# A change to a kernel

A Trainium2 kernel in raw Bass. Each change is traced through the code before it is run; then its result is given, and at the end why.

## The inputs

From the reference program:

~~~python
D_MODEL = 1024
BATCH = 1
SEQ = 256
DEPTH = 2
EPS = 1e-6
A_GROUPS = 4
A_GROUP_DIM = 128
A_CHUNK = 128
A_WIDTH = A_GROUPS * A_GROUP_DIM
B_WINDOWS = (2, 4, 8, 16)
B_GROUPS = 4
B_GROUP_DIM = 128
B_WIDTH = B_GROUPS * B_GROUP_DIM
C_HEADS = 8
C_HEAD = 64
C_WIDTH = C_HEADS * C_HEAD
C_DECAY_LORA = 64
C_AAA_LORA = 64
C_GATE_LORA = 128
C_LORA = C_DECAY_LORA + C_AAA_LORA + C_GATE_LORA
C_PROJ = 3 * C_WIDTH + C_LORA
C_GN_EPS = 64e-5
D_HEADS = 8
D_HEAD = 64
D_WIDTH = D_HEADS * D_HEAD
D_GROUPS = 2
D_STATE = 128
D_CONV = 4
D_CHUNK = 128
D_CONV_DIM = D_WIDTH + 2 * D_GROUPS * D_STATE
N_BRANCH = 4
BRANCH_WIDTH = 512
IN_SPLITS = (2 * A_WIDTH, B_WIDTH, C_PROJ, D_WIDTH, D_CONV_DIM, D_HEADS, N_BRANCH * D_MODEL)
IN_DIM = sum(IN_SPLITS)
D_FF = 3584
N_EXPERTS = 8
TOP_K = 2
N_DENSE = (DEPTH + 1) // 2
N_MOE = DEPTH // 2
kernel_name = 'hybrid_gated_4mixer_moe_trunk'
F32 = jnp.float32
~~~

The reference program's inputs, by name, type and shape:

~~~text
x: float32 [1, 256, 1024]
norm_mix_g: float32 [2, 1024]
w_in: float32 [2, 1024, 8968]
a_ln_g: float32 [2, 512]
a_ln_b: float32 [2, 512]
a_w_s: float32 [2, 4, 128, 128]
a_b_s: float32 [2, 4, 128]
b_w_pool: float32 [2, 4, 128, 128]
b_scale: float32 [2, 512]
c_mix: float32 [2, 1792]
c_w0: float32 [2, 512]
c_w2: float32 [2, 64, 512]
c_a0: float32 [2, 512]
c_a2: float32 [2, 64, 512]
c_g2: float32 [2, 128, 512]
c_k_k: float32 [2, 512]
c_k_a: float32 [2, 512]
c_r_k: float32 [2, 8, 64]
c_ln_g: float32 [2, 512]
c_ln_b: float32 [2, 512]
d_conv_w: float32 [2, 4, 1024]
d_conv_b: float32 [2, 1024]
d_dt_bias: float32 [2, 8]
d_a_log: float32 [2, 8]
d_skip: float32 [2, 8]
d_norm_g: float32 [2, 512]
w_branch: float32 [2, 4, 512, 1024]
w_out: float32 [2, 1024, 1024]
norm_ffn_g: float32 [2, 1024]
ffn_w_gate: float32 [1, 1024, 3584]
ffn_w_up: float32 [1, 1024, 3584]
ffn_w_down: float32 [1, 3584, 1024]
moe_router: float32 [1, 1024, 8]
moe_w_gate: float32 [1, 8, 1024, 3584]
moe_w_up: float32 [1, 8, 1024, 3584]
moe_w_down: float32 [1, 8, 3584, 1024]
norm_final_g: float32 [1024]
~~~

## The kernel

This version passes the check below. Parts that the changes do not touch are left out, as marked.

~~~python
from contextlib import ExitStack
import concourse.bass as bass
from concourse import mybir
F32 = mybir.dt.float32
F32R = mybir.dt.float32r
ALU = mybir.AluOpType
ACT = mybir.ActivationFunctionType
AX_X = mybir.AxisListType.X
P = 128
T = 256
D = 1024
DT = D // P
L = 2
NCH = T // P
FF = 3584
FT = FF // P
E = 8
# ... lines 18 to 21 left out
CAP = 96
# ... lines 23 to 77 left out
SW, _n = {}, 0
for _name, _k in SW_LIST:
    SW[_name] = _n
    _n += _k
NSW = _n
NREP = 3 * 512
M_USES = ([("norm1", 0), ("dt", 1), ("cb", 2), ("xt0", 3), ("xt1", 0), ("bt", 1), ("dtT", 2)]
# ... lines 85 to 116 left out
M_PLAN, M_TOTAL = bank_plan(M_USES)
# ... lines 118 to 123 left out
def trunk(nc, x_in, stream, pp_in, cc_in, sw_in, rep_in, out):
    with ExitStack() as ctx:
        def sb(name, shape):
            return ctx.enter_context(nc.sbuf_tensor(name, shape, F32))
        def sem(name):
            return ctx.enter_context(nc.semaphore(name))
# ... lines 130 to 139 left out
        sw = sb("sw", [P, NSW])
# ... lines 141 to 143 left out
        small = sb("small", [P, 256])
# ... lines 145 to 149 left out
        gbank = [ctx.enter_context(nc.psum_tensor(f"g{i}", [P, 512], F32)) for i in range(4)]
        mbank = [ctx.enter_context(nc.psum_tensor(f"m{i}", [P, 512], F32)) for i in range(4)]
        def area(at, n):
            return arena[:, at:at + n]
        def tiles(at, n, w=T):
            return area(at, n * w).rearrange("p (n t) -> p n t", n=n)
        def const(name, n=P):
            return cc[:, CC[name]:CC[name] + n]
        def par(l, name, j=0, rows=P):
# ... lines 159 to 168 left out
        ident, ones, heads = const("ident"), const("ones"), const("heads")
# ... lines 170 to 231 left out
        sq = tiles(13928, DT)
# ... lines 233 to 241 left out
        xg = tiles(18024, DT)
# ... lines 243 to 245 left out
        htok_high = part("htok_high", 22120, [NCH, D])
        htok_low = part("htok_low", 27752, [NCH, D])
        hg_high = part("hg_high", 26216, [DT, 2 * CAP])
        hg_low = part("hg_low", 29800, [DT, 2 * CAP])
# ... lines 250 to 253 left out
        hid_tok = area(10496, 1024)[0:CAP].rearrange("p (b f) -> p b f", b=2)
        put_r = part("put_r", 13312, [NCH, 2 * CAP])
        put = put_r[:, :, :].bitcast(F32)
        back = part("back", 14144, [T])[0:CAP, :]
        ytok_high = part("ytok_high", 14400, [D])[0:CAP, :]
        ytok_low = part("ytok_low", 11520, [D])[0:CAP, :]
        tok_scale, tok_rms, slot_scale = small[:, 44:46], small[:, 46:48], small[0:CAP, 48:50]
        restart = small[:, 64:80]
        comb_tok = small[:, 82:100].rearrange("p (c e) -> p c e", c=NCH)
        place_tok = small[:, 100:118].rearrange("p (c e) -> p c e", c=NCH)
# ... lines 264 to 266 left out
        m_filled = [sem(f"m_filled{i}") for i in range(4)]
        m_drained = [sem(f"m_drained{i}") for i in range(4)]
# ... lines 269 to 275 left out
        sq_ready = sem("sq_ready")
# ... lines 277 to 285 left out
        v_seq = sem("v_seq")
# ... lines 287 to 289 left out
        S = {n: sem(n) for n in (
# ... lines 291 to 294 left out
            "s0_ready cent osq yc_ready gated b_done logits_top probs comb_ready xg_ready scale_ready chosen_ready htok_high_ready htok_low_ready slot_ready back_turned y_low_out rows_in rows_ready rows_turned crow_filled h_again "
            "out_ready counted htok_done flag_ready put_ready back_ready "
            "later_ready sc_later_ready by_head_ready spread_ready sr_ready vr_ready reset_ready y_high_ready y_low_ready mg_high_ready mg_low_ready y_half hg_filled weights_filled hg_high_ready hg_ready silu_tok hid_ready hid_turned eu_high_ready eu_ready y_ready zeroed back_filled back_drained h_split h_split_high gu_part").split()}
        flag = ctx.enter_context(nc.sbuf_tensor("flag", [P, 2], mybir.dt.int32))
        def filled(eng, l, stage):
            bank, n = M_PLAN[stage]
            eng.wait_ge(m_filled[bank], l * M_TOTAL[bank] + n)
        def m_free(eng, l, stage):
            bank, n = M_PLAN[stage]
            if l * M_TOTAL[bank] + n > 1:
                eng.wait_ge(m_drained[bank], l * M_TOTAL[bank] + n - 1)
        def m_done(eng, l, stage):
            bank, n = M_PLAN[stage]
            eng.wait_ge(m_drained[bank], l * M_TOTAL[bank] + n)
# ... lines 309 to 312 left out
        def g_done(eng, l, unit):
            bank, n = G_PLAN[unit]
            eng.wait_ge(g_drained[bank], l * G_TOTAL[bank] + n)
        def mb(stage):
# ... lines 317 to 322 stand in the diff
            c = chunk0(l)
            if unit == ("v", 0):
                unit = ("v", 1)
            if unit in Z_UNITS:
# ... lines 327 to 348 left out
        class Count:
            def __init__(self, eng, own):
                self.eng, self.own, self.n = eng, own, {}
            def add(self, ins, s):
                ins.then_inc(s, 1)
                self.n[id(s)] = self.n.get(id(s), 0) + 1
            def step(self, ins, s=None):
                s = s or self.own
                self.add(ins, s)
                self.eng.wait_ge(s, self.n[id(s)])
        block = ctx.enter_context(nc.Block())
        @block.sync
        def _(sp):
            first = CC["ident"]
            sp.dma_start(cc[:, 0:first], cc_in[:, 0:first]).then_inc(consts_in, 16)
# ... lines 364 to 366 left out
            for s in range(RING):
                sp.dma_start(ring[:, s, :], stream[s]).then_inc(landed[s], 16)
                if s == 1:
                    sp.dma_start(sw[:, :], sw_in[0]).then_inc(layer_in, 16)
                    sp.dma_start(cc[:, first:N_KEPT], cc_in[:, first:N_KEPT]).then_inc(all_consts_in, 16)
# ... lines 372 to 382 left out
            sp.wait_ge(S["flag_ready"], 1)
# ... lines 384 to 391 left out
        def _(pe):
            pe.wait_ge(consts_in, 16)
            def mm(o, a, b, start=True, stop=True):
                return pe.matmul(o, a, b, start=start, stop=stop, skip_group_check=True)
# ... lines 396 to 402 left out
            def fill(l, stage, last):
                last.then_inc(m_filled[M_PLAN[stage][0]], 1)
# ... lines 405 to 547 left out
            def mixer_c(l):
# ... lines 549 to 574 left out
                for c in range(NCH):
# ... lines 576 to 697 left out
                    fill(l, f"O{c}", last)
                    if c == 0:
                        m_done(pe, l, "kt")
                        m_done(pe, l, "nt")
                        m_free(pe, l, "S")
                        for src, to in ((0, cv[:, 0, :]), (1, ub)):
                            for hd in range(H):
                                one = slice(hd * 64, (hd + 1) * 64)
                                last = mm(mb("S")[half(hd), (hd // 2) * 64:(hd // 2 + 1) * 64], kbt[:, src, one], to[:, one], src == 0 and hd < 2, src == 1)
                        fill(l, "S", last)
# ... lines 708 to 742 left out
            def merge(l):
                merge_quarters(l, SIDE_END, 12 * STEPS)
                for i, b in ((0, 0), (1, 0), (0, 1), (1, 1), (2, 0), (2, 1), (3, 0), (3, 1)):
# ... lines 746 to 755 left out
                    last.then_inc(chunks_used if b else half_used, 1)
                    if l == 1 and (i, b) == (2, 1):
                        routed(0)
                        routed(1)
                    if l == 1 and (i, b) == (3, 0):
# ... lines 761 to 783 stand in the diff
                    pe.wait_ge(g_drained[bank], L * G_TOTAL[bank])
                for c in range(NCH):
                    for j in range(4):
                        last = pe.transpose(gbank[2 * i + c][:, j * P:(j + 1) * P], xg[:, 4 * i + j, c * P:(c + 1) * P], ident)
                    last.then_inc(S["htok_done"], 1)
            def norm_sum(l, stage, n):
                m_free(pe, l, stage)
                for j in range(DT):
                    if j % 2 == 0:
                        pe.wait_ge(sq_ready, 4 * n + j // 2 + 1)
                    last = mm(mb(stage)[:, 0:T], ones, sq[:, j, :], j == 0, j == DT - 1)
                fill(l, stage, last)
            def ffn_split():
                low = [ring_low[:, i, :].rearrange("p (b m) -> p b m", b=BLK) for i in range(RING)]
                high = [w_high[:, i, :].rearrange("p (b m) -> p b m", b=BLK) for i in range(2)]
                for s in range(FT):
# ... lines 800 to 806 left out
                    for k, j in both:
                        if s == 0 and j == 0 and k % 2 == 0:
                            pe.wait_ge(S["h_split"], 4 + k // 2 + 1)
                        last = three(gbank[s % 4][:, j * T:(j + 1) * T], high[s % 2][:, DT * j + k, :],
# ... lines 811 to 839 left out
            def overflowed(e):
                done = e * (2 * GROUPS + 4) + (FT + 4)
                for n in range(N_GU):
# ... lines 843 to 846 left out
                    for k in range(4):
                        for j in range(4):
                            last = mm(gbank[2 * up + j // 2][:, (j % 2) * T:(j % 2 + 1) * T], w[:, k, j, :], h[:, 4 * half_k + k, :],
# ... lines 850 to 857 left out
                                  k == 0 and d % 2 == 0, k == FT - 1)
                    if k % 2:
                        last.then_inc(chunks_used, 1)
            def gather(pair, first=False):
# ... lines 862 to 886 stand in the diff
                for i in (lo, lo + 1):
                    for j in range(2):
                        k = 2 * i + j
                        o = bank[i % 2][:, j * T:(j + 1) * T]
# ... lines 891 to 893 left out
            def experts():
# ... lines 895 to 909 left out
                give_back(2, gbank)
            def expert_pass(at, n, par):
                wl = ring_low[:, (MOE0 + n) % RING, :].rearrange("p (k f) -> p k f", k=4)
                wh = we_high[n % 3][:, :].rearrange("p (k f) -> p k f", k=4)
                pe.wait_ge(low_ready, at(N_FFN, L * NS + N_FFN + n + 1))
                for k in ((0, 2, 1, 3) if n == N_FFN - 1 else range(4)):
                    if n < N_GU:
                        bank = gbank[2 * (n // 4 % 2) + n % 4 // 2]
                        kt, mine = 4 * (n % 2) + k, slice(par * CAP, (par + 1) * CAP)
                        last = three(bank[0:CAP, :], hg_high[:, kt, mine], hg_low[:, kt, mine], wh[:, k, :], wl[:, k, :],
                                     kt == 0, kt == DT - 1)
                    else:
                        kt = 2 * (n - N_GU) + k // 2
                        last = three(mbank[2 + k % 2][0:CAP, :], eu_high[:, kt, :], eu_low[:, kt, :], wh[:, k, :], wl[:, k, :],
# ... lines 924 to 928 left out
            def expert(at, pair_at, par):
                for n in range(LAST_PART):
                    if n < 2 and par == 0:
                        pe.wait_ge(S["hg_ready"], pair_at(4, 2 * n + 2))
                    if n == 2 and par == 0:
                        pe.wait_ge(S["hg_ready"], pair_at(4, 4))
# ... lines 935 to 939 left out
                    if n == 2:
                        pe.wait_ge(S["y_low_out"], at(2, 2))
                        pe.wait_ge(S["back_ready"], at(2, 1))
                        if par == 0:
                            pe.wait_ge(S["slot_ready"], pair_at(1, 1))
# ... lines 945 to 948 left out
                    if n >= 6 and (n - 6) % 4 == 0 and n <= 30:
                        g = (n - 6) // 4
                        pe.wait_ge(S["hid_ready"], at(GROUPS, g + 1))
                        if g == 0:
                            pe.wait_ge(S["back_drained"], at(4, 4))
                            for c in range(NCH):
                                last = pe.transpose(mbank[c][0:CAP, 4 * CAP:4 * CAP + P], put[:, c, par * CAP:(par + 1) * CAP], ident)
# ... lines 956 to 960 left out
                        for j in range(4):
                            last = pe.transpose(mbank[g % 2][:, j * CAP:(j + 1) * CAP], hid_tok[:, g % 2, j * P:(j + 1) * P],
                                                ident[0:CAP, 0:CAP])
# ... lines 964 to 968 left out
                    expert_pass(at, n, par)
            def router():
                routed(3)
                tokens(1)
# ... lines 973 to 984 stand in the diff
                for c in range(NCH):
                    pe.transpose(mbank[0][0:E, c * P:(c + 1) * P], place_tok[:, c, 0:E], ident)
                    last = pe.transpose(mbank[1][0:E, c * P:(c + 1) * P], comb_tok[:, c, 0:E], ident)
                last.then_inc(S["rows_turned"], 1)
                pe.wait_ge(S["rows_in"], 1)
                for c in range(NCH):
                    last = mm(mbank[2][:, c * P:(c + 1) * P], ones[:, 0:P], rstd[:, c * P:(c + 1) * P])
                for e in range(E):
                    last = mm(gbank[e // 2][:, (e % 2) * T:(e % 2 + 1) * T], ident[0:E, e:e + 1].to_broadcast([E, P]), routeT[:, 0, :])
                last.then_inc(S["crow_filled"], 1)
                pe.wait_ge(S["h_again"], 1)
            chosen = rt[:, 0:16].rearrange("p (c e) -> p c e", c=NCH)
            for l in range(L):
# ... lines 998 to 1012 left out
                if l == 0:
                    norm_sum(l, "norm2", 2 * l + 1)
                    pe.wait_ge(h_ready, 2 * DT * l + 2 * DT)
                    for i in range(4):
                        pe.wait_ge(g_drained[i], (l + 1) * G_TOTAL[i])
                        pe.wait_ge(m_drained[i], (l + 1) * M_TOTAL[i])
                    ffn_split()
                else:
                    router()
# ... lines 1022 to 1027 left out
            for j in range(DT):
                if j % 2 == 0:
                    pe.wait_ge(sq_ready, 4 * 2 * L + j // 2 + 1)
                last = mm(mbank[3][:, 0:T], ones, sq_last[:, j, :], j == 0, j == DT - 1)
            last.then_inc(m_filled[0], 1)
        @block.scalar
        def _(act):
# ... lines 1035 to 1039 left out
            def drain(l, stage, ins):
                q.add(ins, m_drained[M_PLAN[stage][0]])
            def norm(x_done, stage_filled, root, sq=sq, total=mbank[0]):
                A(small[:, 63:64], eps, ACT.Sqrt).then_inc(a_seq, 1)
                q.n[id(a_seq)] = q.n.get(id(a_seq), 0) + 1
                for i in range(4):
                    x_done(i)
                    q.add(A(sq[:, 2 * i:2 * i + 2, :], x[:, 2 * i:2 * i + 2, :], ACT.Square), sq_ready)
                stage_filled()
                root(A(rms[:, :], total[:, 0:T], ACT.Sqrt, scale=1.0 / D, bias=eps))
            def evacuate(l, units):
                for unit in units:
                    name, i = unit
                    act.wait_ge(chunks_used, unit_chunk(l, unit) + 1)
                    src = gb(unit)[:, :]
# ... lines 1055 to 1077 left out
            def mixer_d(l):
# ... lines 1079 to 1083 left out
                drain(l, "bt", A(btok[:, :, :], mb("bt")[:, 0:T].rearrange("p (g n) -> p g n", g=2), ACT.Copy))
# ... lines 1085 to 1093 left out
                drain(l, "st", A(st[:, :, :], mb("st")[:, :].rearrange("p (g n) -> p g n", g=2), ACT.Copy))
# ... lines 1095 to 1111 left out
            def mixer_c(l):
# ... lines 1113 to 1129 left out
                for i in range(2):
                    filled(act, l, f"cg{i}")
                    drain(l, f"cg{i}", A(gg[:, 2 * i:2 * i + 2, :], mb(f"cg{i}")[:, :].rearrange("p (j t) -> p j t", j=2), ACT.Copy))
# ... lines 1133 to 1142 left out
                for c in range(NCH):
                    filled(act, l, f"vt{c}")
                    drain(l, f"vt{c}", A(cv[:, c, :], mb(f"vt{c}")[:, :], ACT.Copy))
                side("sr")
                z_highs(l, SIDE_AT["kt"][0] // 2 + N_SLOTS)
                for i, name in enumerate(("kt", "nt")):
                    filled(act, l, name)
                    drain(l, name, A(kbt[:, i, :], mb(name)[:, :], ACT.Copy))
                side("kt")
                for c in range(NCH):
                    side(f"s1{c}", f"s3{c}")
                    for v in range(LEVELS):
# ... lines 1155 to 1166 left out
                        for g, st_ in enumerate((f"z{v}{c}", f"y{v}{c}") if v == LEVELS - 1 else (f"z{v}{c}",)):
                            filled(act, l, st_)
                            drain(l, st_, A(zz[:, 4 * g:4 * g + 4, :], mb(st_)[:, :].rearrange("p (i t) -> p i t", i=4), ACT.Copy))
# ... lines 1170 to 1179 left out
                    for i in range(2):
                        drain(l, f"W{i}{c}", A(wb[:, i * T:(i + 1) * T], mb(f"W{i}{c}")[:, 0:T], ACT.Copy))
                    side(f"U{c}")
                    filled(act, l, f"U{c}")
                    drain(l, f"U{c}", A(ub, mb(f"U{c}")[:, :], ACT.Copy))
                    side(f"O{c}")
                    filled(act, l, f"O{c}")
                    drain(l, f"O{c}", A(oo[:, :, c * P:(c + 1) * P], mb(f"O{c}")[:, :].rearrange("p (j t) -> p j t", j=4), ACT.Copy))
# ... lines 1188 to 1194 left out
            def z_highs(l, upto):
                while highs[0] < 2 * l * N_LATE + min(upto, 2 * N_LATE):
# ... lines 1197 to 1201 left out
                    A(half_slot(l, m, b), half_ring(ring, l, m, b), ACT.Copy).then_inc(z_high_ready, 1)
                    highs[0] += 1
            highs = [0]
            def y_split(l, branch):
                for i in range(2):
# ... lines 1207 to 1209 left out
                    A(y_high[:, two, :], (yA, yB, yC, yD)[branch][:, two, :], ACT.Copy).then_inc(S["y_high_ready"], 1)
            def gates(l, lo, hi):
                for q4 in range(lo, hi):
# ... lines 1213 to 1224 left out
                    if (step, i) == (2, 0):
                        m_done(act, l, "b0")
                        m_done(act, l, "b1")
                        act.wait_ge(a_seq, q.n[id(a_seq)])
# ... lines 1229 to 1232 left out
            def z_high(l, n):
# ... lines 1234 to 1237 left out
                A(w_high[:, n % 2, :], ring[:, c % RING, :], ACT.Copy).then_inc(high_ready, 1)
            def split_h(n):
                for i in range(4):
                    act.wait_ge(h_ready, DT * n + 2 * i + 2)
                    A(h_high[:, 2 * i:2 * i + 2, :], h[:, 2 * i:2 * i + 2, :], ACT.Copy).then_inc(S["h_split_high"], 1)
            def high(n):
                slot = (FFN0 + n) % RING
                act.wait_ge(landed[slot], 16 * ((FFN0 + n) // RING + 1))
                A(w_high[:, n % 2, :], ring[:, slot, :], ACT.Copy).then_inc(high_ready, 1)
            def dense():
                for s in range(FT):
                    act.wait_ge(chunks_used, FFN0 + s + 1)
                    if s >= 7:
                        act.wait_ge(ffn_drained, s - 6)
                    A(sil[:, s % 7, :], gbank[s % 4][:, 0:T], ACT.Silu).then_inc(silu_done, 1)
                    high(s + 2)
# ... lines 1254 to 1263 stand in the diff
                    if ending:
                        (act.wait_ge(chunks_used, N_CHUNKS) if i else act.wait_ge(S["y_half"], E))
                    A(ytok_high[:, i * 512:(i + 1) * 512], mbank[2 + i][0:CAP, :], ACT.Copy).then_inc(S["y_ready"], 1)
            def moe_high(n):
                slot = (MOE0 + n) % RING
                act.wait_ge(landed[slot], 16 * ((MOE0 + n) // RING + 1))
                act.wait_ge(chunks_used, MOE0 - N_OUT)
                A(we_high[n][:, :], ring[:, slot, :], ACT.Copy).then_inc(high_ready, 1)
            def expert_part(at, n):
# ... lines 1273 to 1275 left out
                A(we_high[n % 3][:, :], ring[:, slot, :], ACT.Copy).then_inc(high_ready, 1)
# ... lines 1277 to 1281 left out
                if n % 4 == 0 and 4 <= n <= N_GU:
                    g = n // 4 - 1
                    act.wait_ge(chunks_used, at(N_FFN, MOE0 + n - 2))
                    A(sil_tok[:, g % 2, :], gbank[2 * (g % 2)][0:CAP, :], ACT.Silu).then_inc(S["silu_tok"], 1)
                if n == 9:
                    act.wait_ge(S["hid_turned"], at(GROUPS, 1))
                    for c in range(NCH):
                        A(back[:, c * P:(c + 1) * P], mbank[c][0:CAP, 4 * CAP:4 * CAP + P], ACT.Copy).then_inc(S["back_ready"], 1)
                if n >= 9 and (n - 9) % 4 == 0 and n <= 33:
                    g = (n - 9) // 4
                    act.wait_ge(S["hid_turned"], at(GROUPS, g + 1))
# ... lines 1293 to 1299 stand in the diff
                        after = lambda n, c: pair * (2 * n) + (par * n + n + c)
                        for n in range(2, N_FFN):
                            expert_part(at, n)
                            if par and n == 39:
                                gathered(lambda n, c: pair * n + (n + c))
# ... lines 1305 to 1314 left out
            def overflowed(e):
                for g in range(GROUPS):
                    act.wait_ge(chunks_used, e * N_FFN + (N_CHUNKS + 4 * g + 2))
                    for i in range(2):
                        A(sil2[:, i, :], gbank[i][:, :], ACT.Silu).then_inc(silu_done, 1)
            for l in range(L):
# ... lines 1321 to 1339 left out
                if l == 0:
                    m_done(act, l, "S")
                    act.wait_ge(S["ya_ready"], NCH)
                    act.dma_start(sw[:, :], sw_in[1]).then_inc(layer_in, 16)
                gates(l, SIDE_END, 12 * STEPS)
                for i in range(4):
# ... lines 1346 to 1348 left out
                    A(mg_high[:, 2 * i:2 * i + 2, :], mg[i], ACT.Copy).then_inc(S["mg_high_ready"], 1)
# ... lines 1350 to 1354 left out
                if l == 0:
                    norm(lambda i: g_done(act, l, ("out", i)), lambda: filled(act, l, "norm2"), lambda ins: drain(l, "norm2", ins))
# ... lines 1357 to 1359 left out
                else:
                    q.add(A(small[:, 63:64], eps, ACT.Sqrt), a_seq)
# ... lines 1362 to 1368 left out
                    drain(l, "norm2", A(tok_rms, mbank[0][:, 0:2 * E:E], ACT.Sqrt, scale=1.0 / D, bias=eps))
                    act.wait_ge(S["scale_ready"], 1)
                    for i in range(2):
                        for c in range(NCH):
                            act.wait_ge(S["htok_done"], 2 * i + c + 1)
                            A(htok_high[:, c, i * 512:(i + 1) * 512], gbank[2 * i + c][:, :], ACT.Copy,
                              scale=tok_scale[:, c:c + 1]).then_inc(S["htok_high_ready"], 1)
# ... lines 1376 to 1379 left out
                    act.wait_ge(S["flag_ready"], 1)
# ... lines 1381 to 1385 left out
            norm(lambda i: act.wait_ge(S["back_drained"], 4 * E + i + 1), lambda: act.wait_ge(m_filled[0], L * M_TOTAL[0] + 1),
                 lambda ins: q.add(ins, m_drained[0]), sq_last, mbank[3])
# ... lines 1388 to 1422 left out
        def _(dve):
# ... lines 1424 to 1431 left out
            def drain(stage, ins):
                q.add(ins, m_drained[M_PLAN[stage][0]])
# ... lines 1434 to 1452 left out
                    ins = V.tensor_tensor_scan(d_cs[:, tc], cc[0:H, CC["ones"]:CC["ones"] + P], d_abs[:, tc], 0.0, ALU.mult, ALU.add)
# ... lines 1454 to 1471 left out
            def mix(l, i):
                unit = ("c", i)
                dve.wait_ge(S["zc_kept"], CT * l + 2 * i + 2)
                for j in range(2):
                    z = zc[:, 2 * i + j, 2:T + 1]
                    ins = V.scalar_tensor_tensor(z, gb(unit)[:, j * T:(j + 1) * T - 1], par(l, "mix", 2 * i + j), z, ALU.mult, ALU.add)
                    q.add(ins, g_drained[G_PLAN[unit][0]] if j else v_seq)
            def mixer_d(l):
# ... lines 1480 to 1527 left out
                for c in range(NCH):
# ... lines 1529 to 1531 left out
                    for j in range(4):
                        ins = V.scalar_tensor_tensor(yD[:, j, c * P:(c + 1) * P], conv[:, j, c * P:(c + 1) * P], par(l, "skip", j),
                                                     mb(f"yd{c}")[:, j * P:(j + 1) * P], ALU.mult, ALU.add)
                        (q.add(ins, v_seq) if j < 3 else drain(f"yd{c}", ins))
                m_done(dve, l, "yd1")
                m_done(dve, l, "yd0")
                dve.wait_ge(v_seq, q.n[id(v_seq)])
# ... lines 1539 to 1548 left out
                dve.wait_ge(S["yd_ready"], q.n[id(S["yd_ready"])])
# ... lines 1550 to 1575 left out
            def mixer_c(l):
# ... lines 1577 to 1591 left out
                dve.wait_ge(v_seq, q.n[id(v_seq)])
# ... lines 1593 to 1611 left out
                dve.wait_ge(v_seq, q.n[id(v_seq)])
                for j in range(4):
                    q.add(V.scalar_tensor_tensor(k2[:, j, :], k2[:, j, :], 1.0, k[:, j, :], ALU.add, ALU.mult), v_seq)
                dve.wait_ge(v_seq, q.n[id(v_seq)])
# ... lines 1616 to 1624 left out
                dve.wait_ge(v_seq, q.n[id(v_seq)])
# ... lines 1626 to 1651 left out
                for c in range(NCH):
                    for g in range(2):
# ... lines 1654 to 1657 left out
                        drain(f"n{g}{c}", TT(xx[:, four, :], mb(f"n{g}{c}")[:, :].rearrange("p (i t) -> p i t", i=4), over(const("low2"), 4), ALU.mult))
# ... lines 1659 to 1698 left out
                    if c == 0:
                        filled(dve, l, "S")
                        drain("S", TT(s0[:, :, :], mb("S")[:, 0:256].rearrange("p (j f) -> p j f", j=4), along(small[:, 28:32], 64), ALU.mult))
# ... lines 1702 to 1728 left out
                dve.wait_ge(v_seq, q.n[id(v_seq)])
# ... lines 1730 to 1776 left out
            def merge(l):
                products(l, SIDE_END, 12 * STEPS)
                z_lows(l, 2 * N_LATE)
                for i in range(N_OUT):
# ... lines 1781 to 1784 left out
                    if l == 1:
                        g_done(dve, l, unit)
                        for k in (2 * i, 2 * i + 1):
                            ins = V.tensor_scalar(xg[:, k, :], x[:, k, :], par(l, "norm_ffn", k), None, ALU.mult)
                            (q.add(ins, S["xg_ready"]) if k % 2 else q.add(ins, v_seq))
                        if i in (1, 2):
                            expert_low(lambda n, c: c, i - 1)
            def expert_low(at, n):
                dve.wait_ge(high_ready, at(N_FFN, L * NS + N_FFN + n + 1))
# ... lines 1794 to 1807 left out
            def dense():
                for n in range(FT):
# ... lines 1810 to 1813 left out
                    TT(gu_tmp, gbank[n % 4][:, T:2 * T], sil[:, n % 7, :], ALU.mult).then_inc(S["gu_part"], 1)
# ... lines 1815 to 1828 left out
            def overflowed(e):
                done = e * (2 * GROUPS + 4) + (FT + 4)
                for g in range(GROUPS):
                    dve.wait_ge(chunks_used, e * N_FFN + (N_CHUNKS + 4 * g + 4))
                    for i in range(2):
                        dve.wait_ge(silu_done, e * (2 * GROUPS) + (FT + 2 * g + i + 1))
                        TT(gu[:, 4 * g + 2 * i:4 * g + 2 * i + 2, :], gbank[2 + i][:, :].rearrange("p (j t) -> p j t", j=2),
# ... lines 1836 to 1843 left out
                    TT(x2, m2, x2, ALU.add).then_inc(S["b_done"], 1)
            def put_tokens(pair, first=False):
                for par in range(2):
                    for c in range(NCH):
# ... lines 1848 to 1860 stand in the diff
                    x2 = x[:, 2 * i:2 * i + 2, :]
                    TT(x2, bank[i % 2][:, :].rearrange("p (j t) -> p j t", j=2), x2, ALU.add).then_inc(S["back_drained"], 1)
            def expert_part(at, pair_at, n, par):
                expert_low(at, n)
                if n == 2:
                    for i in range(2):
                        dve.wait_ge(S["y_ready"], at(2, i + 1))
                        TT(ytok_low[:, i * 512:(i + 1) * 512], mbank[2 + i][0:CAP, :], ytok_high[:, i * 512:(i + 1) * 512],
# ... lines 1869 to 1873 left out
                if n >= 6 and (n - 6) % 4 == 0 and n <= 30:
# ... lines 1875 to 1878 left out
                    if g == 0 and par == 0:
                        dve.wait_ge(S["slot_ready"], pair_at(1, 1))
                    V.scalar_tensor_tensor(hid_tok[:, g % 2, :], gbank[2 * (g % 2) + 1][0:CAP, :], slot_scale[:, par:par + 1], sil_tok[:, g % 2, :],
                                           ALU.mult, ALU.mult).then_inc(S["hid_ready"], 1)
                if n >= 10 and (n - 10) % 4 == 0 and n <= 34:
                    g = (n - 10) // 4
                    dve.wait_ge(S["eu_high_ready"], at(GROUPS, g + 1))
# ... lines 1886 to 1892 stand in the diff
                        after = lambda n, c: pair * (2 * n) + (par * n + n + c)
                        for n in range(2, N_FFN):
                            expert_part(at, lambda n, c: pair * n + c, n, par)
                            if par and n == 10:
                                dve.wait_ge(S["back_turned"], at(1, 1))
                                put_tokens(pair)
                            if par and n == 39:
                                gathered(lambda n, c: pair * n + (n + c))
# ... lines 1901 to 1908 left out
                for i in range(2):
                    dve.wait_ge(S["y_ready"], 2 * E + i + 1)
                    TT(ytok_low[:, i * 512:(i + 1) * 512], mbank[2 + i][0:CAP, :], ytok_high[:, i * 512:(i + 1) * 512],
# ... lines 1912 to 1914 left out
                give_back(at, 2, gbank)
            def router():
                for i in (2, 3):
                    dve.wait_ge(m_drained[i], L * M_TOTAL[i])
                    V.memset(mbank[i][0:CAP, :], 0.0).then_inc(S["zeroed"], 1)
                q.add(V.memset(small[:, 82:118], 0.0), v_seq)
# ... lines 1921 to 1928 stand in the diff
                v1, v2, dd = small[:, 32:34], small[:, 34:36], small[:, 36:38]
                p1, p2_ = small[:, 40:42], small[:, 42:44]
                logits = mbank[1][:, 0:16].rearrange("p (c e) -> p c e", c=NCH)
                def pick(lg, top, first):
                    q.step(V.tensor_reduce(top, lg, AX_X, ALU.max))
                    q.step(TT(r3(4), lg, along(top, E), ALU.is_equal))
# ... lines 1935 to 1955 stand in the diff
                q.step(TT(comb_tok[:, :, 0:E], r3(4), r3(5), ALU.add), S["comb_ready"])
                V.memset(back.bitcast(F32), 0.0).then_inc(S["back_ready"], 1)
            def htok_lows(i, c):
                dve.wait_ge(S["htok_high_ready"], 2 * i + c + 1)
                two = slice(i * 512, (i + 1) * 512)
                V.scalar_tensor_tensor(htok_low[:, c, two], gbank[2 * i + c][:, :], tok_scale[:, c:c + 1], htok_high[:, c, two],
                                       ALU.mult, ALU.subtract).then_inc(S["htok_low_ready"], 1)
            def again():
                own = Count(dve, S["rows_ready"])
                for c in range(NCH):
                    own.step(V.tensor_scalar(rstd[:, c * P:(c + 1) * P], ident, tok_scale[:, c:c + 1], None, ALU.mult))
                dve.wait_ge(S["rows_turned"], 1)
                own.step(V.tensor_copy(routeT[:, 3, :], mbank[0][0:E, 0:T]))
                own.step(V.scalar_tensor_tensor(routeT[:, 0, :], routeT[:, 3, :], CAP + 0.5, mbank[1][0:E, 0:T], ALU.is_gt, ALU.mult), S["rows_in"])
                dve.wait_ge(S["crow_filled"], 1)
                for i in range(4):
                    own.step(V.tensor_copy(crow[:, 2 * i:2 * i + 2, :], gbank[i][:, :].rearrange("p (j t) -> p j t", j=2)))
                for k in range(DT):
                    own.step(TT(h[:, k, :], xg[:, k, :], mbank[2][:, 0:T], ALU.mult))
                own.step(marker(), S["h_again"])
            for l in range(L):
# ... lines 1977 to 1983 left out
                if l == 0:
                    q.step(V.memset(by_head[:, :, :], 0.0))
                    for j in range(4):
                        ins = V.tensor_copy(by_head[:, j, 2 * j:2 * j + 2], cc[:, CC["heads"]:CC["heads"] + P:64])
                        (q.step(ins, S["by_head_ready"]) if j == 3 else q.add(ins, v_seq))
# ... lines 1989 to 2002 left out
                if l == 0:
                    merge(l)
                    low(0)
                    norm(lambda: m_done(dve, l, "norm2"), lambda k: par(l, "norm_ffn", k), h_ready, lambda i: split_h(1, i))
                    dense()
                else:
                    router()
# ... lines 2010 to 2019 left out
            dve.wait_ge(m_drained[0], L * M_TOTAL[0] + 1)
# ... lines 2021 to 2023 left out
def kernel(x, norm_mix_g, w_in, a_ln_g, a_ln_b, a_w_s, a_b_s, b_w_pool, b_scale, c_mix, c_w0, c_w2, c_a0, c_a2, c_g2,
# ... lines 2025 to 2060 left out
    for l in range(L):
        put = {"norm_mix": cols(f(norm_mix_g)[l]), "norm_ffn": cols(f(norm_ffn_g)[l]), "mix": cols(f(c_mix)[l]), "w0": cols(f(c_w0)[l]),
# ... lines 2063 to 2070 left out
    sw = np.zeros((L, P, NSW), np.float32)
    rep = np.zeros((L, P, NREP), np.float32)
    for l in range(L):
        put = {"w_s": f(a_w_s)[l].transpose(2, 0, 1).reshape(P, 512), "pool": f(b_w_pool)[l].transpose(1, 0, 2).reshape(P, 512),
# ... lines 2075 to 2086 left out
    put = {"ident": i == j, "ones": np.ones((P, T)), "heads": i // 64 == j // 64, "strict_up": i < j, "incl_up": i <= j,
# ... lines 2088 to 2108 left out
~~~

## The check

Each version is built for the chip and then run in the instruction-level simulator with its race detector on. The run must end, and the outputs must be finite and agree with the reference within bounds. A version can fail by a data race, a semaphore race, a deadlock, NaN or inf, wrong values, a read of memory that it has not written, or a refusal by the build. The simulator fills memory that was never written with NaN and refuses most reads of bytes that still belong to an earlier tile. The race detector takes semaphore waits and drains, with what follows from them, as order. Queue order serves between TensorE's matmuls and transposes, except in the row-tile case below; on another engine it does not order a compute instruction's write after an earlier compute instruction's read, whatever the distance. It also counts as data races, when nothing orders them, two engines on one PSUM bank and 32-partition quadrant, reads included; two matmuls from different row tiles of one tiling mode into one bank and quadrant; and two Pool instructions in which different Q7 cores both read or both write the same 16 partitions, the cores being counted from each operand's start partition. A wait on an engine's compute instruction covers its earlier compute instructions. Most reads of SBUF or PSUM bytes last written under another tensor's name are refused, padding included.

## Change 1, to the kernel above

~~~diff
--- before.py
+++ after.py
@@ -317,6 +317,11 @@
             return mbank[M_PLAN[stage][0]]
         def gb(unit):
             return gbank[G_PLAN[unit][0]]
+        def gathered_in(i, first):
+            return (mbank[0][:, 0:4 * CAP], mbank[1][:, 128:128 + 4 * CAP], gbank[2][:, 0:4 * CAP], gbank[3][:, 0:4 * CAP])[i] \
+                if first else gbank[i][:, 0:4 * CAP]
+        def weights_at(first):
+            return 40 if first else 4 * CAP
         def chunk0(l):
             return l * MIX1
         def unit_chunk(l, unit):
@@ -761,23 +766,31 @@
                         routed(2)
                         tokens(0)
             def routed(i):
-                pe.wait_ge(sq_ready, 4 * (2 * L - 1) + i + 1)
-                if i == 0:
-                    m_free(pe, 1, "norm2")
-                for c in range(NCH):
-                    for k in (2 * i, 2 * i + 1):
-                        last = mm(mbank[0][:, c * E:(c + 1) * E], sq[:, k, c * P:(c + 1) * P], ones[:, 0:E], c == 0 and k == 0, k == DT - 1)
-                if i == 3:
-                    fill(1, "norm2", last)
+                def squares():
+                    pe.wait_ge(sq_ready, 4 * (2 * L - 1) + i + 1)
+                    if i == 0:
+                        m_free(pe, 1, "norm2")
+                    for c in range(NCH):
+                        for k in (2 * i, 2 * i + 1):
+                            last = mm(mbank[0][:, c * E:(c + 1) * E], sq[:, k, c * P:(c + 1) * P], ones[:, 0:E], c == 0 and k == 0, k == DT - 1)
+                    if i == 3:
+                        fill(1, "norm2", last)
+                def logits():
+                    if i == 0:
+                        pe.wait_ge(m_drained[1], L * M_TOTAL[1])
+                    pe.wait_ge(S["xg_ready"], 12 + i + 1)
+                    for c in range(NCH):
+                        for k in (2 * i, 2 * i + 1):
+                            last = mm(mbank[1][:, c * E:(c + 1) * E], xg[:, k, c * P:(c + 1) * P],
+                                      sw[:, SW["router"] + E * k:SW["router"] + E * (k + 1)], c == 0 and k == 0, k == DT - 1)
+                    if i == 3:
+                        last.then_inc(m_filled[1], 1)
+                if i < 3:
+                    squares()
+                    logits()
                 else:
-                    pe.wait_ge(m_drained[1], L * M_TOTAL[1])
-                pe.wait_ge(S["xg_ready"], i + 1)
-                for c in range(NCH):
-                    for k in (2 * i, 2 * i + 1):
-                        last = mm(mbank[1][:, c * E:(c + 1) * E], xg[:, k, c * P:(c + 1) * P],
-                                  sw[:, SW["router"] + E * k:SW["router"] + E * (k + 1)], c == 0 and k == 0, k == DT - 1)
-                if i == 3:
-                    last.then_inc(m_filled[1], 1)
+                    logits()
+                    squares()
             def tokens(i):
                 for c in range(NCH):
                     bank, n = G_PLAN[("out", 2 * i + c)]
@@ -862,25 +875,31 @@
                 def block(src, i, j):
                     k = 2 * i + j
                     for c in range(NCH):
-                        last = mm(gbank[i][:, j * 2 * CAP:(j + 1) * 2 * CAP], src[:, c, k * P:(k + 1) * P], put_r[:, c, :],
+                        last = mm(gathered_in(i, first)[:, j * 2 * CAP:(j + 1) * 2 * CAP], src[:, c, k * P:(k + 1) * P], put_r[:, c, :],
                                   src is htok_high and j == 0 and c == 0, src is htok_low and c == 1)
                     return last
                 if first:
-                    for i in range(4):
-                        if i % 2 == 0:
-                            pe.wait_ge(S["htok_low_ready"], i + 2)
-                        for j in range(2):
-                            block(htok_high, i, j)
-                for i in range(4):
-                    for src in ((htok_low,) if first else (htok_high, htok_low)):
-                        for j in range(2):
-                            last = block(src, i, j)
-                    last.then_inc(S["hg_filled"], 1)
+                    m_done(pe, 1, "norm2")
+                some = 2 if first else 1
+                for i in range(0, 4, some):
+                    for src in (htok_high, htok_low):
+                        if first:
+                            pe.wait_ge(S["htok_high_ready"], i + 2)
+                            if i == 2 or src is htok_low:
+                                pe.wait_ge(S["htok_low_ready"], i + 2)
+                        for k in range(i, i + some):
+                            for j in range(2):
+                                last = block(src, k, j)
+                            if src is htok_low:
+                                last.then_inc(S["hg_filled"], 1)
                 pe.wait_ge(S["comb_ready"], 1)
+                if first:
+                    pe.wait_ge(S["flag_ready"], 1)
+                at = weights_at(first)
                 for par in range(2):
                     for c in range(NCH):
                         weight = comb_tok[:, c, par:par + 1] if first else comb_tok[:, c, bass.ds(pair * 2 + (2 + par), 1)]
-                        last = mm(mbank[1][0:CAP, 4 * CAP + par:4 * CAP + par + 1], put[:, c, par * CAP:(par + 1) * CAP], weight,
+                        last = mm(mbank[1][0:CAP, at + par:at + par + 1], put[:, c, par * CAP:(par + 1) * CAP], weight,
                                   par == 0 and c == 0, c == 1)
                 last.then_inc(S["weights_filled"], 1)
             def give_back(lo, bank=mbank):
@@ -973,12 +992,10 @@
                 pe.wait_ge(S["chosen_ready"], 1)
                 mm(mbank[1][:, 16:24], const("incl_up"), chosen[:, 0, :], True, True)
                 mm(mbank[1][:, 24:32], ones[:, 0:P], chosen[:, 0, :], False, False)
-                mm(mbank[1][:, 24:32], const("incl_up"), chosen[:, 1, :], False, True)
+                mm(mbank[1][:, 24:32], const("incl_up"), chosen[:, 1, :], False, True).then_inc(S["counted"], 1)
                 mm(mbank[1][:, 32:40], ones[:, 0:P], chosen[:, 0, :], False, False)
                 mm(mbank[1][:, 32:40], ones[:, 0:P], chosen[:, 1, :], False, True).then_inc(S["counted"], 1)
-                pe.wait_ge(S["flag_ready"], 1)
                 pe.wait_ge(S["put_ready"], 2 * NCH)
-                pe.wait_ge(S["htok_high_ready"], 4)
                 gather(0, True)
             def again():
                 pe.wait_ge(S["back_drained"], 4 * E + 4)
@@ -1254,10 +1271,10 @@
                 for n in range(FT + 2, N_FFN):
                     act.wait_ge(chunks_used, FFN0 + n - 1)
                     high(n)
-            def gathered(pair_at):
+            def gathered(pair_at, first=False):
                 for i in range(4):
                     act.wait_ge(S["hg_filled"], pair_at(4, i + 1))
-                    A(hg_high[:, 2 * i:2 * i + 2, :], gbank[i][:, 0:4 * CAP].rearrange("p (j s) -> p j s", j=2), ACT.Copy)\
+                    A(hg_high[:, 2 * i:2 * i + 2, :], gathered_in(i, first).rearrange("p (j s) -> p j s", j=2), ACT.Copy)\
                         .then_inc(S["hg_high_ready"], 1)
             def output(ending=False):
                 for i in range(2):
@@ -1293,7 +1310,7 @@
                     A(eu_high[:, 4 * g:4 * g + 4, :], mbank[g % 2][:, 0:4 * CAP].rearrange("p (j s) -> p j s", j=4), ACT.Copy)\
                         .then_inc(S["eu_high_ready"], 1)
             def experts():
-                gathered(lambda n, c: c)
+                gathered(lambda n, c: c, True)
                 with act.Fori(0, E // 2 - 1) as pair:
                     for par in range(2):
                         at = lambda n, c: pair * (2 * n) + (par * n + c)
@@ -1848,13 +1865,13 @@
                         place = place_tok[:, c, par:par + 1] if first else place_tok[:, c, bass.ds(pair * 2 + (2 + par), 1)]
                         ins = V.tensor_scalar(put_r[:, c, par * CAP:(par + 1) * CAP], const("slots", CAP), 1.0, place, ALU.add, ALU.is_equal)
                         ins.then_inc(S["put_ready"], 1)
-            def gathered(pair_at):
+            def gathered(pair_at, first=False):
                 for i in range(4):
                     dve.wait_ge(S["hg_high_ready"], pair_at(4, i + 1))
-                    TT(hg_low[:, 2 * i:2 * i + 2, :], gbank[i][:, 0:4 * CAP].rearrange("p (j s) -> p j s", j=2),
+                    TT(hg_low[:, 2 * i:2 * i + 2, :], gathered_in(i, first).rearrange("p (j s) -> p j s", j=2),
                        hg_high[:, 2 * i:2 * i + 2, :], ALU.subtract).then_inc(S["hg_ready"], 1)
                 dve.wait_ge(S["weights_filled"], pair_at(1, 1))
-                V.tensor_copy(slot_scale, mbank[1][0:CAP, 4 * CAP:4 * CAP + 2]).then_inc(S["slot_ready"], 1)
+                V.tensor_copy(slot_scale, mbank[1][0:CAP, weights_at(first):weights_at(first) + 2]).then_inc(S["slot_ready"], 1)
             def give_back(at, lo, bank=mbank):
                 for i in (lo, lo + 1):
                     dve.wait_ge(S["back_filled"], at(4, i + 1))
@@ -1886,7 +1903,7 @@
                     TT(eu_low[:, 4 * g:4 * g + 4, :], mbank[g % 2][:, 0:4 * CAP].rearrange("p (j s) -> p j s", j=4),
                        eu_high[:, 4 * g:4 * g + 4, :], ALU.subtract).then_inc(S["eu_ready"], 1)
             def experts():
-                gathered(lambda n, c: c)
+                gathered(lambda n, c: c, True)
                 with dve.Fori(0, E // 2 - 1) as pair:
                     for par in range(2):
                         at = lambda n, c: pair * (2 * n) + (par * n + c)
@@ -1921,8 +1938,6 @@
                 q.step(V.memset(restart, 1.0))
                 q.step(V.memset(restart[:, 0:16:8], 0.0))
                 merge(1)
-                m_done(dve, 1, "norm2")
-                q.step(V.reciprocal(tok_scale, tok_rms), S["scale_ready"])
                 dve.wait_ge(m_filled[1], L * M_TOTAL[1] + 1)
                 flat2 = lambda i: rt[:, 16 * i:16 * i + 16]
                 r3 = lambda i: flat2(i).rearrange("p (c e) -> p c e", c=NCH)
@@ -1935,21 +1950,24 @@
                     q.step(V.tensor_tensor_scan(flat2(5), restart, flat2(4), 0.0, ALU.mult, ALU.add))
                     q.step(V.scalar_tensor_tensor(flat2(first), flat2(5), 1.0, flat2(4), ALU.is_equal, ALU.mult))
                 pick(logits, v1, 1)
+                m_done(dve, 1, "norm2")
+                q.step(V.reciprocal(tok_scale, tok_rms), S["scale_ready"])
                 q.step(V.scalar_tensor_tensor(flat2(3), flat2(1), -3.0e38, mbank[1][:, 0:16], ALU.mult, ALU.add))
                 pick(r3(3), v2, 2)
                 q.step(TT(flat2(0), flat2(1), flat2(2), ALU.add), S["chosen_ready"])
                 q.step(TT(dd, v1, v2, ALU.subtract))
                 q.step(TT(dd, dd, tok_scale, ALU.mult), S["logits_top"])
-                for c in range(NCH):
-                    htok_lows(0, c)
+                htok_lows(0, 0)
                 dve.wait_ge(S["counted"], 1)
                 q.step(TT(place_tok[:, :, 0:E], mbank[1][:, 16:32].rearrange("p (c e) -> p c e", c=NCH), r3(0), ALU.mult))
                 put_tokens(0, True)
+                htok_lows(0, 1)
+                for c in range(NCH):
+                    htok_lows(1, c)
+                dve.wait_ge(S["counted"], 2)
                 q.step(V.tensor_reduce(small[:, 80:81], mbank[1][:, 32:40], AX_X, ALU.max))
                 q.step(V.tensor_scalar(small[:, 80:81], small[:, 80:81], CAP + 0.5, None, ALU.is_gt))
                 q.step(V.tensor_copy(flag[:, 0:1], small[:, 80:81]), S["flag_ready"])
-                for c in range(NCH):
-                    htok_lows(1, c)
                 dve.wait_ge(S["probs"], 1)
                 q.add(TT(r3(4), r3(1), along(p1, E), ALU.mult), v_seq)
                 q.step(TT(r3(5), r3(2), along(p2_, E), ALU.mult))
~~~

### Trace

1. The hunks in order.
 - Helpers: `gathered_in(i, first)` gives `mbank[0][:, 0:384]`, `mbank[1][:, 128:512]`, `gbank[2]`, `gbank[3]` for the first gather, else `gbank[i]`. `weights_at` gives column 40 or 384.
 - PE `routed`: split into `squares` and `logits`, order swapped for i = 3. The wait on `xg_ready` goes from `i + 1` to `12 + i + 1`.
 - PE `gather`: new targets, new waits on `norm2`, `htok_high_ready`, `htok_low_ready`, `flag_ready`.
 - PE `router`: a first `counted` increment after columns 24:32. The waits on `flag_ready` and `htok_high_ready` are removed.
 - ACT and DVE `gathered(…, first)`: read the new places. `slot_scale` reads column 40.
 - DVE `router`: `scale_ready` moved after the first `pick`. `htok_lows` are reordered, and the flag computation moves behind them with `counted >= 2`.

2. Shapes of the helpers. CAP = 96, so 4 * CAP = 384, and 128 + 384 = 512 is the end of the 512-column bank. Block j of `gathered_in` covers columns j * 192 to j * 192 + 192, which is 0:192 and 192:384. Weights at 40:42 lie after the counts at 32:40 and before 128. Every slice is in bounds.

3. `routed`, the counts. PE waits `pe.wait_ge(sq_ready, 4 * (2 * L - 1) + i + 1)`, with L = 2: 13, 14, 15, 16. `sq_ready` gets four increments per norm, and three norms precede this one, so 12 is its base. The new line `pe.wait_ge(S["xg_ready"], 12 + i + 1)` asks for the same 13 to 16 of another semaphore. Does `xg_ready` also have a base of 12?

4. The incrementer in the printed code is DVE `merge`: `if l == 1:` … `for k in (2 * i, 2 * i + 1)` … `(q.add(ins, S["xg_ready"]) if k % 2 else q.add(ins, v_seq))`. `q.add` does `ins.then_inc(s, 1)`. Here i runs over `range(N_OUT)`, and xg has DT = 8 rows, so i = 0..3. The odd k are 1, 3, 5, 7, so the increments total 4. `l == 1` occurs once: l = 0 calls `merge(l)` without this branch, and l = 1 calls `merge(1)` inside `router`. The final value is 4.

5. Could left-out lines add 12 earlier ones? The removed wait was `i + 1`, the value for a base of zero. With a base of 12 it would have been met before any xg row was written, and nothing else printed orders PE's read of `xg[:, k, …]` after DVE's `tensor_scalar`. The `sq_ready` increment comes from ACT's Square, which is not shown waiting on xg. The passing version under the race detector therefore points to a base of zero. `xg_ready` is not touched by any other changed line.

6. Trace of the stop. PE `merge(1)` reaches `if l == 1 and (i, b) == (2, 1): routed(0)`. `squares()` passes when `sq_ready` is 13. `logits()` waits for `m_drained[1]`, then for `xg_ready >= 13`. At that point DVE has handled out units 0, 1, 2 at most, so the value is at most 3. Unit 3 needs PE's (3, 0) and (3, 1) matmuls, which stand behind the blocked wait on the same in-order queue. DVE then stays in `g_done(dve, l, unit)` for unit 3. Even with unit 3 done the value would be 4, short of 13. PE, DVE and ACT all stay waiting.

7. Swapped order for i = 3: `logits` then `squares`. `m_filled[1]` is raised after logits, and `fill(1, "norm2")` after squares. DVE waits `m_filled[1]` first, then, after `pick`, `m_done(dve, 1, "norm2")`. ACT drains norm2 from `m_filled[0]` without needing DVE's pick. `scale_ready` is raised by the same step as before, and ACT waits for it before htok_high. No cycle lies there.

8. `counted`: PE raises 1 after 24:32 and 2 after 32:40. DVE waits 1, then reads `mbank[1][:, 16:32]`. Meanwhile PE writes `mbank[1][:, 32:40]` with no wait between. The PSUM page of the Trainium skill says that two engines on one bank and quadrant at once collide, whatever the columns. DVE's read at 16:32 is not ordered against PE's two later matmuls, so this pair would be a data race if reached.

9. First gather. PE waits `put_ready >= 4`, `norm2` drained and `htok_high_ready >= 2`, then `block(htok_high, 1, j)` writes `mbank[1][:, 128:512]`. DVE reads `mbank[1][:, 32:40]` with `tensor_reduce` after `put_tokens`. Its `flag_ready` is waited for by PE only before the weights. This is a second unordered pair on bank m1, again only if reached. The bits are harmless: a start on `mbank[1]` clears flags and leaves the counts' data.

10. Remaining waits. `htok_low_ready` gets (0,0), (0,1), (1,0), (1,1), so 2 and 4 match `i + 2` for i = 0 and 2. The `gbank[2]` start waits for 4 lows, after DVE's last read of it. `slot_scale` reads columns 40:42 after `weights_filled`, which is where PE wrote them.

11. Weighing. The wait for 13 of a semaphore whose printed increments total 4 is certain on every schedule, and it sits in `routed(0)`, before `router`'s counts and the gather. The bank m1 races of steps 8 and 9 lie behind it and would be met only if left-out lines gave `xg_ready` twelve earlier increments. The forecast is that the run stops with PE, DVE and ACT waiting on each other.

Verdict before the run: it deadlocks (chance of passing: 2 in 100).

### Result

The version deadlocked.

~~~text
DeadlockException: Deadlock detected!
simulate(): machine quiescent with 49 timeline(s) still parked — deadlock:
  core 0 I-13193: parked on SemWait { wait: SyncWait { sync_type: semaphore, id: 110, ant_name: Some("g_drained3"), wait_mode: sem_ge_imm, wait_value: Some(26), wait_reg: None }, receive_overhead_ns: 8 }
  core 0 I-16179: parked on SemWait { wait: SyncWait { sync_type: semaphore, id: 106, ant_name: Some("chunks_used"), wait_mode: sem_ge_imm, wait_value: Some(136), wait_reg: None }, receive_overhead_ns: 7 }
  core 0 I-17338: parked on SemWait { wait: SyncWait { sync_type: semaphore, id: 96, ant_name: Some("barrier_Pool_Activation_PE_DVE_SP_gather"), wait_mode: sem_ge_imm, wait_value: Some(4), wait_reg: None }, receive_overhead_ns: 8 }
[cut]
~~~

## Trying a fix

Steps 3 to 6 found this fault. Of `xg_ready`'s four increments, `routed(0)` asks for 13. The cut message omits that wait; `g_drained3` at 26 and `chunks_used` at 136 are likely waits behind blocked PE. The base must return to zero; the hidden bank races need ordering too.

~~~diff
--- before.py
+++ after.py
@@ -779,5 +779,5 @@
                     if i == 0:
                         pe.wait_ge(m_drained[1], L * M_TOTAL[1])
-                    pe.wait_ge(S["xg_ready"], 12 + i + 1)
+                    pe.wait_ge(S["xg_ready"], i + 1)
                     for c in range(NCH):
                         for k in (2 * i, 2 * i + 1):
@@ -896,4 +896,5 @@
                 if first:
                     pe.wait_ge(S["flag_ready"], 1)
+                    pe.wait_ge(S["hg_ready"], 2)
                 at = weights_at(first)
                 for par in range(2):
@@ -993,5 +994,5 @@
                 mm(mbank[1][:, 16:24], const("incl_up"), chosen[:, 0, :], True, True)
                 mm(mbank[1][:, 24:32], ones[:, 0:P], chosen[:, 0, :], False, False)
-                mm(mbank[1][:, 24:32], const("incl_up"), chosen[:, 1, :], False, True).then_inc(S["counted"], 1)
+                mm(mbank[1][:, 24:32], const("incl_up"), chosen[:, 1, :], False, True)
                 mm(mbank[1][:, 32:40], ones[:, 0:P], chosen[:, 0, :], False, False)
                 mm(mbank[1][:, 32:40], ones[:, 0:P], chosen[:, 1, :], False, True).then_inc(S["counted"], 1)
@@ -1961,10 +1962,9 @@
                 dve.wait_ge(S["counted"], 1)
                 q.step(TT(place_tok[:, :, 0:E], mbank[1][:, 16:32].rearrange("p (c e) -> p c e", c=NCH), r3(0), ALU.mult))
+                q.step(V.tensor_reduce(small[:, 80:81], mbank[1][:, 32:40], AX_X, ALU.max))
                 put_tokens(0, True)
                 htok_lows(0, 1)
                 for c in range(NCH):
                     htok_lows(1, c)
-                dve.wait_ge(S["counted"], 2)
-                q.step(V.tensor_reduce(small[:, 80:81], mbank[1][:, 32:40], AX_X, ALU.max))
                 q.step(V.tensor_scalar(small[:, 80:81], small[:, 80:81], CAP + 0.5, None, ALU.is_gt))
                 q.step(V.tensor_copy(flag[:, 0:1], small[:, 80:81]), S["flag_ready"])
~~~

`xg_ready` now asks for 1 to 4. One `counted` increment ends all count matmuls before DVE reads them, and the reduce precedes `put_ready`, which gates the gather. The weights share `mbank[1]` with the second gathered block, so PE now waits for `hg_ready` at 2, which covers ACT's and DVE's reads. DVE reaches those subtractions without `weights_filled`, so no cycle forms. The remaining risk is reuse of areas in left-out lines; a pass is likely. Chance of passing: 85 in 100.

The patched version passed the check.

The run confirms that the four edits together remove the deadlock and leave no reported race; none was tested alone, and the patched version was not run on a chip. It is a cure. It gives up the early `counted` increment and the overlap of the weight matmuls with the reads of `mbank[1]`, and it puts the `tensor_reduce` of the counts in front of `put_tokens`. By the printed lines, `gbank[0]`, idle once `put_ready` reaches 4, could hold the second block without the `hg_ready` wait.

## Why change 1 failed

A `wait_ge` passes only if the increments of its own semaphore reach its value; this follows from the printed code. Before the change, `i + 1` matched one increment per out unit and ordered each xg pair before PE's read.

The hidden rule is that of the check: two engines on one PSUM bank and quadrant need order, reads included. The first gather then used `gbank[1]`, and one `counted` increment ended all the counts. A chip (not run) would hang on the first fault too: the debugging page of the Trainium skill names unsatisfiable semaphore waits as a cause of kernel hangs.

The trace in hindsight. The forecast of a deadlock was right. Steps 3 and 4, and the blocked `routed(0)` of step 6, decided it. Step 6 was too sure that DVE stays in `g_done` for unit 3: lines 1781 to 1784, left out, stand before that call, and DVE may be parked there instead. The deadlock is the same either way.

Step 5 inferred the zero base with increment lines left out; the passing run with `i + 1` supports it. Step 7 rested partly on the left-out ACT lines around the norm2 drain.

The m1 races of steps 8 and 9 were not reached in the failing run. The patched version orders both pairs: `counted` rises once, after all counts, and the `tensor_reduce` stands before `put_tokens`.

Step 10 checked only columns for the weights. It missed that PE's weight matmuls into `mbank[1]` were not ordered after the reads of `mbank[1][:, 128:512]` by ACT and DVE in `gathered`. That third conflict is closed by the wait for `hg_ready` at 2.

To carry over. When a wait's value gains a base offset, count that semaphore's own increments up to the wait; a base that is right for a neighbouring semaphore such as `sq_ready` need not hold for one that is raised in a single layer only.
